# A change to a kernel

A Trainium2 kernel in Tile for eight cores. Each change is traced through the code before it is run; then its result is given, and at the end why.

## The inputs

From the reference program:

~~~python
D_MODEL = 2048
BATCH = 1
SEQ = 256
DEPTH = 1
N_META = 16
MIX_WIDTH = D_MODEL
POOL_WIDTH = MIX_WIDTH // 2
CONV_WIDTH = MIX_WIDTH - POOL_WIDTH
POOL_WINDOWS = (2, 4, 8, 16)
N_POOL_GROUPS = len(POOL_WINDOWS)
POOL_GROUP_DIM = POOL_WIDTH // N_POOL_GROUPS
CONV_HEADS = 8
CONV_KSIZE = 31
IN_WIDTH = POOL_WIDTH + 2 * CONV_WIDTH
PEER_HEADS = 8
PEER_NKEYS = 128
PEER_EXPERTS = PEER_NKEYS * PEER_NKEYS
PEER_QDIM = 256
PEER_HALF = PEER_QDIM // 2
PEER_TOPK = 16
PEER_ROWS = 16
RMS_EPS = 1e-6
LN_EPS = 1e-5
kernel_name = "hymba_pool_conformer_peer_block"
_drawn_inputs = setup_float32
def setup_float32(seed: int = 0) -> dict:
    key = jax.random.key(0)
    ks = jax.random.split(key, 20)
    f32 = jnp.float32
    D, L = D_MODEL, DEPTH
    def nrm(k, shape, scale):
        return jax.random.normal(k, shape, f32) * scale
    return {
        "x": nrm(ks[0], (BATCH, SEQ, D), 1.0),
        "meta_tokens": nrm(ks[1], (N_META, D), 1.0),
        "mix_norm_g": 1.0 + nrm(ks[2], (L, D), 0.02),
        "w_in": nrm(ks[3], (L, D, IN_WIDTH), D ** -0.5),
        "pool_w": nrm(ks[4], (L, N_POOL_GROUPS, POOL_GROUP_DIM, POOL_GROUP_DIM), POOL_GROUP_DIM ** -0.5),
        "pool_scale": 1.0 + nrm(ks[5], (L, POOL_WIDTH), 0.02),
        "conv_dw_w": nrm(ks[6], (L, CONV_KSIZE, CONV_WIDTH), CONV_KSIZE ** -0.5),
        "conv_dw_b": nrm(ks[7], (L, CONV_WIDTH), 0.02),
        "conv_ln_g": 1.0 + nrm(ks[8], (L, CONV_WIDTH), 0.02),
        "conv_ln_b": nrm(ks[9], (L, CONV_WIDTH), 0.02),
        "conv_pw_w": nrm(ks[10], (L, CONV_WIDTH, CONV_WIDTH), CONV_WIDTH ** -0.5),
        "conv_pw_b": nrm(ks[11], (L, CONV_WIDTH), 0.02),
        "w_out": nrm(ks[12], (L, MIX_WIDTH, D), MIX_WIDTH ** -0.5),
        "ffn_norm_g": 1.0 + nrm(ks[13], (L, D), 0.02),
        "peer_wq": nrm(ks[14], (L, D, PEER_HEADS * PEER_QDIM), D ** -0.5),
        "peer_keys": nrm(ks[15], (L, PEER_HEADS, 2, PEER_NKEYS, PEER_HALF), PEER_HALF ** -0.5),
        "peer_down": nrm(ks[16], (L, PEER_EXPERTS, D), D ** -0.5),
        "peer_up": nrm(ks[17], (L, PEER_EXPERTS, D), 0.5),
        "final_norm_g": 1.0 + nrm(ks[18], (D,), 0.02),
    }
def setup_float32(seed=0):
    import zlib
    import numpy as np
    out = dict(_drawn_inputs(seed))
    spreads = {}
    factors = {}
    for name, (base, spread) in spreads.items():
        noise = np.random.default_rng([zlib.crc32(name.encode()), seed]).standard_normal(out[name].shape)
        drawn = base * np.exp(spread * noise) if base else spread * noise
        out[name] = __import__('jax').numpy.asarray(drawn.astype(out[name].dtype))
    for name, factor in factors.items():
        out[name] = (out[name] * factor).astype(out[name].dtype)
    return out
def setup_inputs():
    return {k: jnp.asarray(v).astype(jnp.bfloat16) for k, v in setup_float32(0).items()}
~~~

## The kernel

This version passes the check below. Parts that the changes do not touch are left out, as marked.

~~~python
from contextlib import ExitStack
from concourse import mybir
import concourse.bass as bass
BF = mybir.dt.bfloat16
F32 = mybir.dt.float32
U32 = mybir.dt.uint32
ALU = mybir.AluOpType
AF = mybir.ActivationFunctionType
AX = mybir.AxisListType
X8 = ("core_a", "core_b", "hbm")
RG = [list(range(8))]
P = 128
D = 2048
T = 256
NM = 16
TT = T + NM
RMS_EPS = 1e-6
LN_EPS = 1e-5
NEG = -3.0e38
DEPTH = 3
BY_PE = (0, 1, 2, 3, 4, 5, 8, 9, 14)
RING = 6
def input_shard_spec():
    return {
        "conv_dw_w": (None, None, X8),
        "conv_dw_b": (None, X8),
        "pool_scale": (None, X8),
        "conv_pw_w": (None, None, X8),
        "conv_pw_b": (None, X8),
        "w_out": (None, None, X8),
        "ffn_norm_g": (None, X8),
        "final_norm_g": (X8,),
        "peer_wq": (None, None, X8),
        "peer_keys": (None, X8, None, None, None),
        "peer_down": (None, X8, None),
        "peer_up": (None, X8, None),
    }
def kernel(tc, ins, outs):
    nc = tc.nc
    out = outs[0]
    pid = nc.partition_id()
    grp = pid // 2
    half = pid % 2
    SYNC = mybir.DependencyInfo(mybir.DependencyClass.Sync, mybir.DependencyReason.DATA)
    chain = []
    class Ordered:
        def __init__(self, eng):
            self.eng = eng
        def __getattr__(self, op):
            f = getattr(self.eng, op)
            def call(*args, **kw):
                return tc.keep_in_program_order(f(*args, **kw))
            return call
    pe, dve, act_, pool, sp = (Ordered(e) for e in (nc.tensor, nc.vector, nc.scalar, nc.gpsimd, nc.sync))
    act_.preload_act_table(AF.Silu)
    def load(dst, src, paced=True, after=None):
        i = sp.dma_start(out=dst, in_=src)
        if after is not None:
            tc.add_manual_dep(i.ins, after.ins.name, SYNC, reason="leave the queues to an exchange")
        if paced:
            if len(chain) >= DEPTH:
                tc.add_manual_dep(i.ins, chain[-DEPTH].ins.name, SYNC, reason="pace loads")
            chain.append(i)
        return i
    with tc.sbuf_pool(name="persist", bufs=1) as pp:
        def T1(shape, dt, name):
            return pp.tile(shape, dt, name=name)
        f1 = [T1([P, 8, 130], F32, f"f1_{a}") for a in range(2)]
        b1 = [T1([P, 8, 256], BF, f"b1_{a}") for a in range(2)]
        f3 = [T1([P, 8, 130], F32, f"f3_{a}") for a in range(2)]
        bk = [T1([P, 3, P], BF, f"bk_{a}") for a in range(2)]
        p1 = [T1([P, 130], F32, f"p1_{a}") for a in range(2)]
        p3 = p1
        p2 = [T1([P, 256], BF, f"p2_{a}") for a in range(2)]
        pk = [T1([48, P], BF, f"pk_{a}") for a in range(2)]
        V16 = lambda t: t[:].bitcast(BF)
        dT = T1([P, 8, 2048], F32, "dT")
        dTv = dT[:].rearrange("p k e -> p (k e)").bitcast(BF).rearrange("p (k e two) -> p k e two", k=8, two=2)
        gel = [T1([P, 2048], BF, f"gel{a}") for a in range(2)]
        act = [T1([P, 16, P], BF, f"act{a}") for a in range(2)]
        wq = T1([P, 16, 256], BF, "wq")
        keysT = T1([P, 2, P], F32, "keysT")
        h2t = T1([P, 2, 256], F32, "h2t")
        gfin = T1([P, 256], BF, "gfin")
        rs3 = T1([P, 2], F32, "rs3")
        rsb = [T1([P, P], F32, f"rsb{a}") for a in range(2)]
        ident = T1([P, P], BF, "ident")
        identf = T1([P, P], F32, "identf")
        onesf = T1([P, P], F32, "onesf")
        onesb = T1([P, 1], BF, "onesb")
        iota = T1([P, P], BF, "iota")
        mhalf = T1([P, 4], F32, "mhalf")
        pool.memset(mhalf[:], -0.5)
        def rsqrt(ap, n):
            pool.tensor_tensor(ap, ap, mhalf[:, 0:n], ALU.pow)
        with tc.collective(replica_groups=RG, sems=16,
                           shared_outs=[t[:] for t in f1 + b1 + f3 + bk]) as cc, ExitStack() as ctx:
            sems = list(cc.sems)
            sent = {}
            def gather(dst, src, k, whole=None, form="R p f -> S p R f", sizes=None):
                n = sent[k][1] if k in sent else 0
                n += cc.remote_dma_broadcast_einops(dst, src, remote_sem=sems[k], repeat=form, sizes=sizes)
                sent[k] = whole if whole is not None else [dst], n
            def deal(dst, src, k):
                gather(dst, src, k, form="R (j c) f -> S (R j) c f", sizes={"c": 8, "j": 16})
            def scatter(dst, src, k):
                sent[k] = [dst], cc.remote_dma_broadcast_einops(dst, src, remote_sem=sems[k],
                                                              rearrange="R p S f -> S p R f")
            def arrive(k):
                dst, n = sent[k]
                cc.wait_inc(sems[k], n, acquire=dst)
            tail = ctx.enter_context(ExitStack())
            ptp = tail.enter_context(tc.psum_pool(name="ptp", bufs=2))
            with tc.psum_pool(name="pfl", bufs=2) as pfl, tc.psum_pool(name="pmm", bufs=4) as pmm:
                ring = []
                wqsrc = ins["peer_wq"][0].rearrange("(p k) x -> p k x", k=16)
                dnt = pp.tile([P, RING, 512], F32, name="dnt")
                evac = [0]
                late_loads = []
                first = []
                def slot(n):
                    return first[0][:, n % RING, :] if n < RING or 2 * RING <= n < 3 * RING else dnt[:, n % RING, :]
                def before(n):
                    return n - 2 * RING if n < 4 * RING else n - RING
                def last_read(n):
                    return n | 1 if n // 2 in BY_PE else n
                held = [True]
                evacuated = [None]
                def next_piece(after=None):
                    n = len(ring)
                    if n == 32:
                        return
                    if n // 2 in BY_PE:
                        i, b = n // 2, n % 2
                        load(slot(n).bitcast(BF), ins["peer_down"][0, i * P:(i + 1) * P, b * 1024:(b + 1) * 1024],
                             after=after)
                        ring.append(n)
                        return
                    src = ins["peer_down"][0, n * 64:(n + 1) * 64, :].rearrange("(g e) (q f) -> q e g f", g=2, q=4)
                    dst = slot(n).bitcast(BF).rearrange("p (g f) -> p g f", g=2)
                    for g in range(2):
                        load(dst[:, g], src[:, :, g], g == 1, after=after if g == 0 else None)
                    ring.append(n)
                def fill(cnt, engines="DA", defer=False):
                    todo = []
                    for _ in range(cnt):
                        n = evac[0]
                        if n == 32:
                            break
                        evac[0] += 1
                        src = dst = None
                        if n // 2 in BY_PE:
                            i, b = n // 2, n % 2
                            t = pfl.tile([P, 512], F32, name="tf")[:] if n % 2 else TP()[:].bitcast(F32)
                            both = first[0] if n < RING or 2 * RING <= n < 3 * RING else dnt
                            pairs = both[:, 2 * i % RING:2 * i % RING + 2, :].rearrange("p s f -> p (s f)")
                            pairs = pairs.rearrange("p (r c) -> p c r", c=8)
                            for k in range(4):
                                pe.transpose(t[:, k * P:(k + 1) * P], pairs[:, b * 4 + k], identf[:])
                            src = t.rearrange("p (k e) -> p k e", k=4)
                            dst = dT[:, b * 4:(b + 1) * 4, i * P:(i + 1) * P]
                        todo.append((n, src, dst, engines[n % len(engines)]))
                        if not defer:
                            drain(todo)
                    return todo
                def drain(todo):
                    while todo:
                        n, src, dst, eng = todo.pop(0)
                        if src is not None:
                            mark = act_.copy(dst, src) if eng == "A" else dve.tensor_copy(dst, src)
                        for g in range(2 if src is None else 0):
                            src = slot(n)[:, g * 256:(g + 1) * 256].rearrange("p (h j c) -> p c h j", h=2, c=8)
                            e = n * 64 + g * 32
                            mark = dve.transpose(out=dT[:, :, e:e + 32].rearrange("p c (h j) -> p c h j", h=2), in_=src)
                        while not held[0] and len(ring) < 32 and last_read(before(len(ring))) <= n:
                            next_piece()
                        if late_loads:
                            late_loads[0](2 if len(ring) < 32 else 4)
                        evacuated[0] = mark
                def MM():
                    return pmm.tile([P, 512], F32, name="mm")
                def TP():
                    return ptp.tile([P, 1024], BF, name="tp")
                hg = lambda a, k: V16(f3[a])[:, k // 2, (k % 2) * P:(k % 2 + 1) * P]
                def scores_q(a):
                    arrive(4 + a)
                    st3 = MM()
                    pe.matmul(st3[:, 0:1], f1[a][0:8, 0, 0:P], onesf[0:8, 0:1], start=True, stop=True)
                    dve.tensor_scalar(rs3[:, a:a + 1], st3[:, 0:1], 1.0 / D, RMS_EPS, ALU.mult, ALU.add)
                    rsqrt(rs3[:, a:a + 1], 1)
                    qT = pp.tile([P, 2, P], F32, name="qT")
                    pq = MM()
                    for q in range(2):
                        for k in range(16):
                            pe.matmul(pq[:, q * P:(q + 1) * P], wq[:, k, q * P:(q + 1) * P], hg(a, k),
                                             start=(k == 0), stop=(k == 15))
                    act_.copy(qT[:], pq[:, 0:256].rearrange("p (a b) -> p a b", a=2))
                    return qT
                def scores_s(a, qT):
                    s = pp.tile([P, 2, P], F32, name="s")
                    ps = MM()
                    for q in range(2):
                        pe.matmul(ps[:, q * P:(q + 1) * P], qT[:, q, :], keysT[:, q, :], start=True, stop=True)
                    act_.activation(s[:], ps[:, 0:256].rearrange("p (q n) -> p q n", q=2), AF.Copy,
                                         scale=rs3[:, a:a + 1])
                    return s
                def top16(vals, idx, src, tmp):
                    dve.max(out=vals[:, 0:8], in_=src)
                    dve.match_replace(tmp, vals[:, 0:8], src, NEG)
                    dve.max(out=vals[:, 8:16], in_=tmp)
                    dve.max_index(idx[:, 0:8], vals[:, 0:8], src)
                    dve.max_index(idx[:, 8:16], vals[:, 8:16], tmp)
# ... lines 213 to 215 left out
                work = T1([P, 256], F32, "work")
                def lists(a, s):
                    s2 = work[:].rearrange("p (q n) -> p q n", q=2)
                    for q in range(2):
                        top16(v[a][:, q], vi[a][:, q], s[:, q], s2[:, q])
# ... lines 221 to 223 left out
                def route_top(a):
                    cand = pp.tile([P, 256], F32, name="cand")
                    cand2 = work
                    dve.tensor_tensor(cand[:].rearrange("p (i j) -> p i j", i=16),
                                      v[a][:, 0, :].unsqueeze(2).to_broadcast([P, 16, 16]),
                                      v[a][:, 1, :].unsqueeze(1).to_broadcast([P, 16, 16]), ALU.add)
                    top16(tv[a][:], pos[a][:], cand[:], cand2[:])
                    nm = T1([P, 1], F32, f"nm{a}")
                    dve.tensor_scalar(nm[:], tv[a][:, 0:1], -0.5, None, ALU.mult)
                    return nm
# ... lines 234 to 257 left out
                def send_routes(a, t=None):
                    t = TP() if t is None else t
                    pe.transpose(t[0:48, 0:P], pack[a][:].rearrange("p v k -> p (v k)"), ident[:])
                    dve.tensor_copy(pk[a][:], t[0:48, 0:P])
                    n = 0
                    for w in range(3):
                        n += cc.remote_dma_broadcast_einops(bk[a][:, w, :], pk[a][w * 16:(w + 1) * 16, :],
                                                            remote_sem=sems[6 + a], repeat="R k t -> S (R k) t")
                    sent[6 + a] = [bk[a][:]], n
                GSs = wq[:].rearrange("p (a s h) t -> p a s (h t)", a=2, s=8)
                def gates_mine(a):
                    arrive(6 + a)
                    mine = T1([P, 3, 16], F32, f"mine{a}")
                    dve.tensor_copy(mine[:], bk[a][:, :, bass.ds(pid * 16, 16)])
                    return mine
                def gates_build(a, mine, t4):
                    A = pp.tile([P, 4, P], BF, name="A")
                    B = pp.tile([P, 4, P], BF, name="B")
                    for u in range(4):
                        tt = t4 * 4 + u
                        dve.tensor_scalar(A[:, u, :], iota[:], mine[:, 0, tt:tt + 1], mine[:, 2, tt:tt + 1],
                                          ALU.is_equal, ALU.mult)
                        (dve if u < 2 else pool).tensor_scalar(B[:, u, :], iota[:], mine[:, 1, tt:tt + 1], None,
                                                              ALU.is_equal)
                    return a, t4, A, B
                def gates(built, psum=MM):
                    a, t4, A, B = built
                    GSv = GSs[:, a].rearrange("p s (i t) -> p s i t", t=16)
                    pg = psum()
                    for u in range(4):
                        pe.matmul(pg[:, u * P:(u + 1) * P], B[:, u, :], A[:, u, :], start=True, stop=True)
                    act_.copy(GSv[:, :, :, t4 * 4:(t4 + 1) * 4].rearrange("p s i u -> p u s i"),
                              pg[:].rearrange("p (u s i) -> p u s i", u=4, s=8))
                def send_gates(a):
                    scatter(V16(f1[a])[:, :, 0:256], GSs[:, a], 8 + a)
                def hidden(a, j, ph=None):
                    us = (2, 3) if ph is not None else (0, 1)
                    ph = MM() if ph is None else ph
                    for u in us:
                        i = j * 4 + u
                        for k in range(16):
                            pe.matmul(ph[:, u * P:(u + 1) * P], dTv[:, k // 2, i * P:(i + 1) * P, k % 2], hg(a, k),
                                      start=(k == 0), stop=(k == 15))
                    return ph
                def gelu(a, j, ph):
                    pv = ph[:].rearrange("p (i t) -> p i t", i=4)
                    dve.tensor_tensor(pv, pv, rsb[a][:].unsqueeze(1).to_broadcast([P, 4, P]), ALU.mult)
                    act_.activation(gel[a][:, j * 512:(j + 1) * 512], ph[:], AF.Gelu)
                def spread_rs(a):
                    dgr = pp.tile([P, P], F32, name="dgr")
                    dve.tensor_scalar(dgr[:], identf[:], rs3[:, a:a + 1], None, ALU.mult)
                    pb = MM()
                    pe.matmul(pb[:, 0:P], onesf[:], dgr[:], start=True, stop=True)
                    act_.copy(rsb[a][:], pb[:, 0:P])
                def gated(a, h):
                    if h == 0:
                        arrive(8 + a)
                    G = V16(f1[a])[:, :, 0:256].rearrange("p r (i t) -> p i r t", t=16)
                    s = slice(h * 4, h * 4 + 4)
                    dve.tensor_tensor(
                        act[a][:, s].rearrange("p i (r t) -> p i r t", t=16),
                        gel[a][:, h * 512:(h + 1) * 512].rearrange("p (i r t) -> p i r t", i=4, t=16),
                        G[:, s], ALU.mult)
                with tc.sbuf_pool(name="early", bufs=1) as ep:
                    def E1(shape, dt, name):
                        return ep.tile(shape, dt, name=name)
                    junk = E1([P, 256], BF, "junk")
                    dve.memset(junk[:], 0.0)
                    def warm(n):
                        t = MM()
                        for _ in range(n):
                            pe.matmul(t[:, 0:256], junk[:, 0:P], junk[:], start=True, stop=True)
                    warm(15)
                    spare = lambda k: dT[:, k, 1024:2048].bitcast(BF)
# ... lines 332 to 350 left out
                    def small_loads():
                        for r0, n, ap in ((0, 8, ins["conv_ln_g"][0]), (8, 8, ins["conv_ln_b"][0]),
                                          (16, 1, ins["pool_scale"][0]), (17, 1, ins["conv_pw_b"][0]),
                                          (18, 2, ins["ffn_norm_g"][0].rearrange("(p two) -> two p", two=2))):
                            pool.dma_start(out=vr2[r0:r0 + n, :], in_=rows(ap, n))
                        pool.dma_start(out=gfin[:], in_=ins["final_norm_g"][:].unsqueeze(0).to_broadcast([P, 256]))
# ... lines 357 to 367 left out
                    pool.memset(onesf[:], 1.0)
                    pool.affine_select(out=identf[:], in_=onesf[:], compare_op=ALU.is_equal, fill=0.0, base=0,
                                            pattern=[[-1, P]], channel_multiplier=1)
                    pool.tensor_copy(ident[:], identf[:])
                    pool.memset(onesb[:], 1.0)
                    pool.iota(iota[:], pattern=[[1, P]], base=0, channel_multiplier=0,
                                   allow_small_or_imprecise_dtypes=True)
                    sel8 = E1([P, NM], F32, "sel8")
                    pool.memset(sel8[:], 1.0)
                    pool.affine_select(out=sel8[:], in_=sel8[:], compare_op=ALU.is_ge, fill=0.0, base=0,
                                            pattern=[[-8, NM]], channel_multiplier=1)
                    pool.affine_select(out=sel8[:], in_=sel8[:], compare_op=ALU.is_ge, fill=0.0, base=7,
                                            pattern=[[8, NM]], channel_multiplier=-1)
                    inv = E1([P, 4], F32, "inv")
# ... lines 382 to 388 left out
                    V = lambda c: vcol[:, c:c + 1]
# ... lines 390 to 396 left out
                    def stats(a):
                        if a == 0:
                            act_.activation(gel[1][:, 0:256], mt2[:], AF.Square, accum_out=ssq[:, 2:3])
                            pm_ = MM()
                            pe.matmul(pm_[0:NM, 0:1], sel8[:], ssq[:, 2:3], start=True, stop=True)
                            dve.tensor_scalar(rc[0:NM, 2:3], pm_[0:NM, 0:1], 1.0 / D, RMS_EPS, ALU.mult, ALU.add)
                            dve.tensor_scalar(rc[:, 0:1], ssq[:, 0:1], 1.0 / D, RMS_EPS, ALU.mult, ALU.add)
                            pool.tensor_tensor(rc[:, 0:3:2], rc[:, 0:3:2], mhalf[:, 0:2], ALU.pow)
                        else:
                            dve.tensor_scalar(rc[:, 1:2], ssq[:, 1:2], 1.0 / D, RMS_EPS, ALU.mult, ALU.add)
                            rsqrt(rc[:, 1:2], 1)
                    def spread(a):
                        if a == 0:
                            dve.tensor_scalar(dg[0:NM, 0:NM], identf[0:NM, 0:NM], rc[0:NM, 2:3], None, ALU.mult)
                        c0, c1 = (0, NM + P) if a == 0 else (NM + P, TT)
                        dve.tensor_scalar(dg[:, c1 - P:c1], identf[:], rc[:, a:a + 1], None, ALU.mult)
                        prs = MM()
                        pe.matmul(prs[:, 0:c1 - c0], onesf[:], dg[:, c0:c1], start=True, stop=True)
                        def end():
                            dve.tensor_copy(rstd[:, c0:c1], prs[:, 0:c1 - c0])
                        return end
# ... lines 418 to 455 left out
                    def taps(eng, k0, k1):
                        for k in range(k0, k1):
                            eng.tensor_scalar(diag[:, k, :], ident[:], V(16 + k), 0.5, ALU.mult, ALU.mult)
# ... lines 459 to 470 left out
                    S = E1([P, 4, TT], F32, "S")
                    sq = E1([P, T], BF, "sq")
                    pool.memset(glu[:, 0:30], 0.0)
                    def span(a):
                        return (0, NM + P) if a == 0 else (NM + P, TT)
                    def proj(a, j):
                        c0, c1 = span(a)
                        pj = MM()
                        for k in range(16):
                            pe.matmul(pj[:, 0:c1 - c0], win[j][:, k, :], xT[:, k, c0:c1], start=(k == 0), stop=(k == 15))
                        return pj[:, 0:c1 - c0]
                    def gated_in(a, pa, pg):
                        c0, c1 = span(a)
                        dve.tensor_tensor(xgn[:, c0:c1], pg, rstd[:, c0:c1], ALU.mult)
                        act_.activation(th[:, c0:c1], xgn[:, c0:c1], AF.Tanh, scale=0.5)
                        dve.tensor_tensor(xan[:, c0:c1], pa, rstd[:, c0:c1], ALU.mult)
                    def gated_out(a):
                        c0, c1 = span(a)
                        dve.scalar_tensor_tensor(glu[:, 30 + c0:30 + c1], th[:, c0:c1], 1.0, xan[:, c0:c1],
                                                 ALU.add, ALU.mult)
# ... lines 491 to 503 left out
                    def pooled_end(a):
                        t0 = NM + a * P
                        dve.scalar_tensor_tensor(
                            V16(p1[a])[:, 0:P], S[:, bass.ds(grp, 1), t0:t0 + P].rearrange("p o t -> p (o t)"),
                            isel[:], xp[:, t0:t0 + P], ALU.mult, ALU.subtract)
                        gather(f1[a][:, :, 0:64], p1[a][:, 0:64], a)
                    def conv(a, k0=0, k1=31, pcv=None):
                        t0 = NM + a * P
                        pcv = MM() if pcv is None else pcv
                        for k in range(k0, k1):
                            pe.matmul(pcv[:, 0:P], diag[:, k, :], glu[:, t0 + k:t0 + k + P],
                                      start=(k == 0), stop=(k == 30))
                        return pcv
                    def send_conv_begin(a, pcv):
                        pv = V16(p1[a])[:, P:2 * P]
                        act_.activation(pv, pcv[:, 0:P], AF.Identity, bias=V(47))
                        act_.activation(sq[:, a * P:(a + 1) * P], pcv[:, 0:P], AF.Square, bias=V(47))
                        def end():
                            pst = MM()
                            pe.matmul(pst[:, 0:1], pv, onesb[:], start=True, stop=True)
                            pe.matmul(pst[:, 1:2], sq[:, a * P:(a + 1) * P], onesb[:], start=True, stop=True)
                            dve.tensor_copy(p1[a][:, 128:130], pst[:, 0:2])
                            gather(f1[a][:, :, 64:130], p1[a][:, 64:130], a, [f1[a][:]])
                        return end
                    xres = E1([P, 2, T], BF, "xres")
                    def own_vectors():
                        tps = TP()
                        pe.transpose(tps[:, 0:20], vr2[:], ident[0:20, 0:20])
                        dve.tensor_copy(vcol[:, 48:68], tps[:, 0:20])
                    def own_tables():
                        t = TP()
                        for q in range(2):
                            pe.transpose(t[:, q * P:(q + 1) * P], keyt[:, q, :], ident[:])
                        act_.copy(keysT[:], t[:, 0:256].rearrange("p (a b) -> p a b", a=2))
                        t = TP()
                        for dt in range(2):
                            for a in range(2):
                                pe.transpose(t[:, (dt * 2 + a) * P:(dt * 2 + a + 1) * P],
                                                    xo[:, a, dt:256:2], ident[:])
                        dve.tensor_copy(xres[:], t[:, 0:512].rearrange("p (a b) -> p a b", a=2))
                    def mix_stats(a):
                        arrive(a)
                        st = E1([P, 2], F32, f"st{a}")
                        dve.tensor_reduce(st[:], f1[a][:, :, 128:130].rearrange("p r s -> p s r"), AX.X, ALU.add)
                        mu = E1([P, 2], F32, f"mu{a}")
                        m2 = E1([P, 1], F32, f"m2{a}")
                        dve.tensor_scalar(mu[:], st[:], 1.0 / 1024, None, ALU.mult)
                        dve.scalar_tensor_tensor(m2[:], mu[:, 0:1], mu[:, 0:1], mu[:, 1:2], ALU.mult, ALU.subtract)
                        dve.tensor_scalar(mu[:, 1:2], m2[:], -1.0, LN_EPS, ALU.mult, ALU.add)
                        rsqrt(mu[:, 1:2], 1)
                        dg2 = E1([P, 2, P], F32, f"dg2{a}")
                        poolg = E1([P, 2, P], BF, f"poolg{a}")
                        dve.tensor_scalar(dg2[:, 0, :], identf[:], mu[:, 0:1], None, ALU.mult)
                        dve.tensor_copy(poolg[:], V16(f1[a])[:, bass.ds(grp * 2, 2), 0:P])
                        return poolg, dg2, mu
                    def mix_scale(st):
                        dve.tensor_scalar(st[1][:, 1, :], identf[:], st[2][:, 1:2], None, ALU.mult)
                    def mix_bcast(a, st):
                        poolg, dg2, _ = st
                        pbc = MM()
                        pe.matmul(pbc[:, 0:256], onesf[:], dg2[:].rearrange("p a b -> p (a b)"), start=True, stop=True)
                        return poolg, pbc
                    def mix_pool(a, st):
                        pya = MM()
                        for j in range(2):
                            pe.matmul(pya[:, 0:P], pwl[:, j, :], st[0][:, j, :], start=(j == 0), stop=(j == 1))
                        act_.activation(p2[a][:, 0:P], pya[:, 0:P], AF.Copy, scale=V(64))
                        gather(b1[a][:, :, 0:P], p2[a][:, 0:P], 2 + a)
                    def mix_norm(a, st, r0, rn):
                        fb = V16(f1[a])[:, :, P:2 * P]
                        lnb = st[1][:, 0:256].rearrange("p (a b) -> p a b", a=2)
                        z = act[a][:].rearrange("p a b -> p (a b)").bitcast(F32).rearrange("p (r t) -> p r t", r=8)
                        cvn = gel[a][:, 0:1024].rearrange("p (r t) -> p r t", r=8)
                        r = slice(r0, r0 + rn)
                        dve.tensor_tensor(z[:, r], fb[:, r], lnb[:, 0:1, :].to_broadcast([P, rn, P]), ALU.subtract)
                        dve.tensor_tensor(z[:, r], z[:, r], lnb[:, 1:2, :].to_broadcast([P, rn, P]), ALU.mult)
                        for rr in range(r0, r0 + rn):
                            act_.activation(cvn[:, rr], z[:, rr], AF.Silu, scale=V(48 + rr), bias=V(56 + rr))
                        return cvn
                    def mix_out(a, cvn):
                        pyb = MM()
                        for k in range(8):
                            pe.matmul(pyb[:, 0:P], pww[:, k, :], cvn[:, k, :], start=(k == 0), stop=(k == 7))
                        dve.tensor_scalar(p2[a][:, P:2 * P], pyb[:, 0:P], V(65), None, ALU.add)
                        gather(b1[a][:, :, P:2 * P], p2[a][:, P:2 * P], 2 + a, [b1[a][:]])
                    xa0 = proj(0, 1)
                    spread(0)()
                    taps(dve, 20, 27)
                    small_loads()
                    warm(2)
                    xg0 = proj(0, 2)
                    gated_in(0, xa0, xg0)
                    taps(dve, 27, 29)
                    gated_out(0)
                    taps(dve, 29, 31)
                    xp0 = proj(0, 0)
                    pcv0 = conv(0)
                    end0 = send_conv_begin(0, pcv0)
                    act_.activation(gel[0][:, 0:D], xt[1], AF.Square, accum_out=ssq[:, 1:2])
                    pooled(0, xp0, dve)
                    mark = transposes(1, end0)
                    for n in range(1, 8):
                        if n == 6:
                            for q in range(4):
                                load(wo[:, 4 * q:4 * q + 4], wosrc[:, 4 * q:4 * q + 4])
                        next_piece(mark if n == 1 else None)
                    own_vectors()
                    xa1 = proj(1, 1)
                    warm(3)
                    spread1 = spread(1)
                    xg1 = proj(1, 2)
                    h2own = E1([P, 2, T], F32, "h2own")
                    sqh = E1([P, 2, T], BF, "sqh")
                    def project(a, pieces, middle=None):
                        arrive(2 + a)
                        cs = slice(a * P, (a + 1) * P)
                        pv = V16(p3[a])
                        for dt in range(2):
                            ph = MM()
                            h2 = ph[:, 0:P]
                            pe.matmul(h2, ident[:], xres[:, dt, cs], start=True, stop=False)
                            for k in range(16):
                                rhs = b1[a][:, k, 0:P] if k < 8 else b1[a][:, k - 8, P:2 * P]
                                pe.matmul(h2, wo[:, k, dt:256:2], rhs, start=False, stop=(k == 15))
                            dve.tensor_scalar(pv[:, dt * P:(dt + 1) * P], h2, V(66 + dt), None, ALU.mult)
                            act_.activation(sqh[:, dt, cs], h2, AF.Square)
                            if dt == 0:
                                deal(f3[a][:, :, 0:64], p3[a][:, 0:64], 4 + a)
                                if middle:
                                    middle()
                            act_.copy(h2own[:, dt, cs], h2)
                        fill(pieces, "A")
                        deal(f3[a][:, :, 64:128], p3[a][:, 64:128], 4 + a)
                        pst = MM()
                        for dt in range(2):
                            pe.matmul(pst[0:1, 0:P], onesb[:], sqh[:, dt, cs], start=(dt == 0), stop=(dt == 1))
                        row = p2[a][0:1, :].bitcast(F32)
                        dve.tensor_copy(row, pst[0:1, 0:P])
                        gather(f1[a][0:8, 0, 0:P], row, 4 + a, [f3[a][:], f1[a][:]], form="R p f -> S (R p) f")
                    def residual(a):
                        cs = slice(a * P, (a + 1) * P)
                        pr = MM()
                        for dt in range(2):
                            pe.transpose(pr[:, dt * P:(dt + 1) * P], h2own[:, dt, cs], identf[:])
                        act_.copy(h2t[:, a, :].rearrange("p (c two) -> p two c", two=2),
                                  pr[:, 0:256].rearrange("p (two c) -> p two c", two=2))
                    mix0 = mix_stats(0)
                    spread1()
                    mix_scale(mix0)
                    mix0 = mix_bcast(0, mix0)
                    gated_in(1, xa1, xg1)
                    mix_pool(0, mix0)
                    xp1 = proj(1, 0)
                    cvn0 = mix_norm(0, mix0, 0, 2)
                    mix_norm(0, mix0, 2, 2)
                    gated_out(1)
                    pooled(1, xp1, pool)
                    mix_norm(0, mix0, 4, 4)
                    pooled_end(1)
                    pcv1 = conv(1)
                    todo = fill(2, "D", True)
                    drain(todo[:1])
                    mix_out(0, cvn0)
                    end1 = send_conv_begin(1, pcv1)
                    end1()
                    drain(todo[1:])
                    for q in range(4):
                        load(wq[:, 4 * q:4 * q + 4], wqsrc[:, 4 * q:4 * q + 4], after=evacuated[0] if q == 0 else None)
                    while len(ring) < 2 * RING + 2:
                        next_piece()
                    held[0] = False
                    own_tables()
                    fill(3, "AD")
                    fill(1, "A")
                    mix1 = mix_stats(1)
                    project(0, 1, lambda: mix_scale(mix1))
                    mix1 = mix_bcast(1, mix1)
                    residual(0)
                    mix_pool(1, mix1)
                    cvn1 = mix_norm(1, mix1, 0, 2)
                    mix_norm(1, mix1, 2, 2)
                    mix_norm(1, mix1, 4, 4)
                    todo = fill(1, "D", True)
                    warm(5)
                    q0 = scores_q(0)
                    todo += fill(2, "AD", True)
                    mix_out(1, cvn1)
                    s0 = scores_s(0, q0)
                    spread_rs(0)
                    drain(todo)
                    act_.preload_act_table(AF.Gelu)
                    lists(0, s0)
                    h00 = hidden(0, 0)
                    project(1, 2)
                    fill(2)
                    hidden(0, 0, h00)
                    fill(2)
                    fill(2, "A")
                    gelu(0, 0, h00)
                    residual(1)
                    fill(2, "A")
                    fill(2)
                with tc.sbuf_pool(name="late", bufs=1, reuse_waits="tile") as lp:
                    def L1(shape, dt, name):
                        return lp.tile(shape, dt, name=name)
                    ups = [L1([P, D], BF, f"up{i}") for i in range(16)]
                    up_pieces = iter([(i, b) for i in range(16) for b in range(2)])
                    def load_ups(n):
                        for _ in range(n):
                            i, b = next(up_pieces, (None, None))
                            if i is not None:
                                load(ups[i][:, b * 1024:(b + 1) * 1024],
                                     ins["peer_up"][0, i * P:(i + 1) * P, b * 1024:(b + 1) * 1024])
                    late_loads.append(load_ups)
                    load_ups(8)
                    q1 = scores_q(1)
                    s1 = scores_s(1, q1)
                    route(0, route_top(0))
                    h01 = hidden(0, 1)
                    hidden(0, 1, h01)
                    h10 = hidden(1, 0)
                    send_routes(0)
                    spread_rs(1)
                    gelu(0, 1, h01)
                    hidden(1, 0, h10)
                    fill(2)
                    gelu(1, 0, h10)
                    h11 = hidden(1, 1)
                    hidden(1, 1, h11)
                    lists(1, s1)
                    fill(2)
                    gelu(1, 1, h11)
                    h02 = hidden(0, 2)
                    mine0 = gates_mine(0)
                    g = gates_build(0, mine0, 0)
                    hidden(0, 2, h02)
                    gates(g)
                    g = gates_build(0, mine0, 1)
                    fill(2)
                    gelu(0, 2, h02)
                    h12 = hidden(1, 2)
                    gates(g)
                    g = gates_build(0, mine0, 2)
                    hidden(1, 2, h12)
                    gates(g)
                    g = gates_build(0, mine0, 3)
                    gelu(1, 2, h12)
                    fill(2, "A")
                    gates(g)
                    send_gates(0)
                    fill(2)
                    h03 = hidden(0, 3)
                    nm1 = route_top(1)
                    hidden(0, 3, h03)
                    gelu(0, 3, h03)
                    h13 = hidden(1, 3)
                    for h in range(4):
                        gated(0, h)
                    hidden(1, 3, h13)
                    gelu(1, 3, h13)
                    route(1, nm1)
                    load_ups(32)
                    fin = [act[a][:].rearrange("p i t -> p (i t)") for a in range(2)]
            tail.close()
            with tc.psum_pool(name="pup", bufs=8, reuse_waits="tile") as pu:
                def U():
                    return pu.tile([P, 512], F32, name="u", tag="u")
                acc = [[U() for c in range(4)]]
                pgs = [U() for _ in range(2)]
                acc.append([U() for c in range(4)])
                by4 = lambda t: t[:].rearrange("p (s d) -> p s d", s=4)
                def up(a, i0, i1, cs=range(4)):
                    for i in range(i0, i1):
                        for c in cs:
                            rhs = ups[i][:].rearrange("p (s two d) -> p two s d", s=8, two=2)[:, c // 2, c % 2 * 4:c % 2 * 4 + 4]
                            if a == 0:
                                rhs = ups[i][:, c * 512:(c + 1) * 512]
                            pe.matmul(by4(acc[a][c]) if a else acc[a][c][:], act[a][:, i, :], rhs,
                                      start=(i == 0), stop=(i == 15))
                def evacuate(a, cs):
                    for c in cs:
                        if c % 2:
                            act_.copy(gel[a][:, c * 512:(c + 1) * 512], acc[a][c][:])
                        else:
                            dve.tensor_copy(gel[a][:, c * 512:(c + 1) * 512], acc[a][c][:])
                def partials(h):
                    if h == 0:
                        evacuate(1, (0, 1))
                    else:
                        act_.copy(gel[1][:, 1024:1536], acc[1][2][:])
                        dve.tensor_copy(gel[1][:, 1536:1792], acc[1][3][:, 0:256])
                        act_.copy(gel[1][:, 1792:2048], acc[1][3][:, 256:512])
                    scatter(b1[1][:, :, h * P:(h + 1) * P],
                            gel[1][:, h * 1024:(h + 1) * 1024].rearrange("p (s d) -> p s d", s=8), 11 + 3 * h)
                def summed(a, k, c0, c1, sums, scaled):
                    arrive(k)
                    psm = U()
                    for r in range(8):
                        pe.matmul(psm[:, 0:c1 - c0], ident[:], b1[a][:, r, c0:c1], start=(r == 0), stop=(r == 7))
                    h2 = h2t[:, a, c0:c1]
                    dve.tensor_tensor(h2, psm[:, 0:c1 - c0], h2, ALU.add)
                    act_.activation(gel[0][:, 0:c1 - c0], h2, AF.Square, accum_out=sums)
                    dve.tensor_tensor(scaled, h2, gfin[:, c0:c1], ALU.mult)
                def combine0():
                    summed(0, 10, 0, 256, p3[0][:, 128:129], V16(p3[0])[:, 0:256])
                    gather(f3[0][:, :, 0:129], p3[0][:, 0:129], 12)
                def combine(h):
                    c = 65 * h
                    summed(1, 11 + 3 * h, h * P, h * P + P, p3[1][:, c + 64:c + 65], V16(p3[1])[:, 2 * c:2 * c + P])
                    gather(f3[1][:, :, c:c + 65], p3[1][:, c:c + 65], 13 + 2 * h)
                def total(a, k, col, name):
                    arrive(k)
                    st = pp.tile([P, 1], F32, name=name)
                    dve.tensor_reduce(st[:], f3[a][:, :, col:col + 1].rearrange("p r s -> p s r"), AX.X, ALU.add)
                    return st
                def store(a, eng, issue, r0, r1, st):
                    if a == 0:
                        src = V16(f3[0])[:, r0:r1, 0:256]
                        dst = fin[0][:, r0 * 256:r1 * 256].rearrange("p (r d) -> p r d", d=256)
                    else:
                        src = V16(f3[1])[:, r0:r1].rearrange("p r (h x) -> p r h x", h=2)[:, :, :, 0:P]
                        dst = fin[1][:, r0 * 256:r1 * 256].rearrange("p (r h d) -> p r h d", h=2, d=P)
                    if eng is act_:
                        act_.activation(dst, src, AF.Copy, scale=st[:])
                    else:
                        dve.tensor_scalar(dst, src, st[:], None, ALU.mult)
                    issue.dma_start(out=out[0, a * P:(a + 1) * P, r0 * 256:r1 * 256], in_=fin[a][:, r0 * 256:r1 * 256])
                up(0, 0, 4)
                send_routes(1, pgs[0][:].bitcast(BF))
                up(0, 4, 8)
                mine1 = gates_mine(1)
                for t4 in range(4):
                    g = gates_build(1, mine1, t4)
                    up(0, 8 + t4, 9 + t4)
                    gates(g, lambda: pgs[t4 % 2])
                send_gates(1)
                up(0, 12, 16)
                for h in range(4):
                    gated(1, h)
                evacuate(0, range(4))
                scatter(b1[0][:], gel[0][:].rearrange("p (s d) -> p s d", s=8), 10)
                up(1, 0, 16, (0, 1))
                partials(0)
                combine0()
                up(1, 0, 6, (2, 3))
                combine(0)
                up(1, 6, 16, (2,))
                up(1, 6, 16, (3,))
                st = total(0, 12, 128, "st90")
                dve.tensor_scalar(st[:], st[:], 1.0 / D, RMS_EPS, ALU.mult, ALU.add)
                rsqrt(st[:], 1)
                store(0, dve, sp, 0, 4, st)
                store(0, act_, act_, 4, 8, st)
                st0 = total(1, 13, 64, "st91")
                dve.tensor_scalar(st0[:], st0[:], 1.0 / D, RMS_EPS, ALU.mult, ALU.add)
                partials(1)
                idle = U()
                for _ in range(14):
                    pe.matmul(idle[:, 0:256], ident[:], act[1][:, 0:2, :].rearrange("p i t -> p (i t)"), start=True, stop=True)
                combine(1)
                st = total(1, 15, 129, "st92")
                dve.tensor_scalar(st[:], st[:], 1.0 / D, st0[:], ALU.mult, ALU.add)
                rsqrt(st[:], 1)
                store(1, dve, sp, 0, 2, st)
                store(1, act_, act_, 6, 8, st)
                store(1, dve, sp, 2, 6, st)
~~~

## The check

Each version is built for the chip and then run in the instruction-level simulator with its race detector on. The run must end, and the outputs must be finite and agree with the reference within bounds. A version can fail by a data race, a semaphore race, a deadlock, NaN or inf, wrong values, a read of memory that it has not written, or a refusal by the build. The simulator fills memory that was never written with NaN and refuses most reads of bytes that still belong to an earlier tile. Tile gives a tile its slot at its first write; tiles of one tag take their slots in the order in which the code first writes them, while other ready work may be reordered; a deadlock over slots is found when the kernel is built.

## Change 1, to the kernel above

~~~diff
--- before.py
+++ after.py
@@ -18,7 +18,7 @@
 LN_EPS = 1e-5
 NEG = -3.0e38
 DEPTH = 3
-BY_PE = (0, 1, 2, 3, 4, 5, 8, 9, 14)
+BY_PE = (0, 1, 2, 3, 8)
 RING = 6
 def input_shard_spec():
     return {
@@ -686,23 +686,22 @@
                     todo = fill(1, "D", True)
                     warm(5)
                     q0 = scores_q(0)
-                    todo += fill(2, "AD", True)
                     mix_out(1, cvn1)
                     s0 = scores_s(0, q0)
                     spread_rs(0)
                     drain(todo)
+                    fill(4)
                     act_.preload_act_table(AF.Gelu)
+                    h00 = hidden(0, 0)
+                    project(1, 0)
                     lists(0, s0)
-                    h00 = hidden(0, 0)
-                    project(1, 2)
                     fill(2)
                     hidden(0, 0, h00)
                     fill(2)
                     fill(2, "A")
                     gelu(0, 0, h00)
                     residual(1)
-                    fill(2, "A")
-                    fill(2)
+                    fill(4)
                 with tc.sbuf_pool(name="late", bufs=1, reuse_waits="tile") as lp:
                     def L1(shape, dt, name):
                         return lp.tile(shape, dt, name=name)
@@ -729,32 +728,31 @@
                     fill(2)
                     gelu(1, 0, h10)
                     h11 = hidden(1, 1)
-                    hidden(1, 1, h11)
-                    lists(1, s1)
-                    fill(2)
-                    gelu(1, 1, h11)
-                    h02 = hidden(0, 2)
                     mine0 = gates_mine(0)
                     g = gates_build(0, mine0, 0)
+                    hidden(1, 1, h11)
+                    gates(g)
+                    g = gates_build(0, mine0, 1)
+                    gelu(1, 1, h11)
+                    fill(2)
+                    h02 = hidden(0, 2)
+                    gates(g)
+                    g = gates_build(0, mine0, 2)
                     hidden(0, 2, h02)
                     gates(g)
-                    g = gates_build(0, mine0, 1)
+                    g = gates_build(0, mine0, 3)
                     fill(2)
                     gelu(0, 2, h02)
                     h12 = hidden(1, 2)
                     gates(g)
-                    g = gates_build(0, mine0, 2)
+                    send_gates(0)
                     hidden(1, 2, h12)
-                    gates(g)
-                    g = gates_build(0, mine0, 3)
+                    fill(4)
                     gelu(1, 2, h12)
-                    fill(2, "A")
-                    gates(g)
-                    send_gates(0)
-                    fill(2)
                     h03 = hidden(0, 3)
+                    lists(1, s1)
+                    hidden(0, 3, h03)
                     nm1 = route_top(1)
-                    hidden(0, 3, h03)
                     gelu(0, 3, h03)
                     h13 = hidden(1, 3)
                     for h in range(4):
~~~

### Trace

1. The diff, hunk by hunk.
- `BY_PE` becomes `(0, 1, 2, 3, 8)`. Row blocks 4, 5, 9, 14 (pieces 8-11, 18, 19, 28, 29) leave the PE path, touching load format, `dnt` slots, `TP`/`tf` PSUM tiles and `last_read`.
- Early tail: `todo += fill(2, "AD", True)` goes, `fill(4)` follows `drain(todo)`, `project(1, 2)` becomes `project(1, 0)` and precedes `lists(0, s0)`, and the last fills merge into `fill(4)`.
- Late part: `gates_mine(0)`, the gate builds and `send_gates(0)` move earlier; `lists(1, s1)` and `route_top(1)` move later; fills are regrouped. This touches `A`, `B`, `mm`, `wq` through `GSs`, `work`, semaphores 6 and 8, and `f1[0]`.

2. Do loader and consumer agree on format? `next_piece`, `fill` and `last_read` all test `n // 2 in BY_PE`. Piece 8 now loads `q e g f` in two DMAs, and `drain` transposes it into columns 512-575, c = 0..7. Output partition 32q+hj holds pair (32q+hj)*8+c. The PE form `"p (r c) -> p c r"` puts pair r*8+c on partition r, so the layouts match. Pieces 28, 29 write columns 1792-1919; each block has both its pieces, so no gap stays in `dT`.

3. Can a ring slot be overwritten before its reader? Loads reach 14 pieces before `held[0] = False`. Evacuating 3 adds 14, 15; 5 adds 16, 17; 7 adds 18, 19.
- Evacuating 8 adds 20, since `last_read(8)` is now 8; slot 20 % 6 = 2 is piece 8's `dnt` slot, read by the transposes just issued. Then 9, 10, 11 add 21, 22, 23.
- Evacuating 18 adds 24 (`before(24)` = 18), and so on to 23 adding 29; 24 and 25 add 30 and 31.

Every piece is loaded ahead of its fill. Block 8 needs 16 and 17 together, both loaded at 5. Reuse follows the reads in program order.

4. Are the fill totals enough? 2+3+1+1+1 gives 8 at `drain(todo)`. `fill(4)` gives 12, then 14, 16, 18, and `fill(4)` gives 22, as before.
- `hidden(0, 0)` reads pieces 0-3, then 4-7: piece 7 is drained before it.
- `hidden(0, 1)` and `hidden(1, 1)` need up to 15; 22 are done.
- Late fills give 24, 26, 28, and `fill(4)` gives 32. `h02` needs 16-23 and comes after 26. `h03` needs 24-31 and follows `fill(4)`.

The last trip closes with exactly 32.

5. Does early reuse survive? `spare` covers `dT` columns 1024 up, written from piece 16. Piece 16 still comes after `project(1, 0)` and `hidden(0, 0, h00)`, as the sixth pair of the old order did. Pieces 12-17, held in `first[0]`, are all read before the early pool ends at 22. Where `first` lies is in left-out lines, but its readers and writers keep this order.

6. Can PSUM slots deadlock? Across `project(1, 0)` only `h00` stays live, beside `ph` and `pst`, against `bufs=4`. The late `mm` order is h11, pg, h02, pg, pg, h12, pg, h03, h13. `gelu(1, 1, h11)` waits on DVE behind build 1, which waits for the first `gates` on PE; that matmul waits on build 0 and earlier work, not on this `gelu`. `h02` on PE needs one free slot of four with h11 and pg live. The deferred list now holds one `tf`. No cycle forms.

7. Single-buffered tiles. `A`/`B` are rebuilt each time after `gates(g)` is issued for the former pair: 0, 1, 2, 3 in turn. `s` is taken by `s1` only after `lists(0, s0)`, which still lies in the early part. In the printed lines `work` goes lists(0), route_top(0), lists(1), route_top(1). `GSs` overwrites `wq` after `scores_q(1)` has read it.

8. Could earlier gates land on a peer's live `f1[0]`? A sender passes `arrive(6)` only after every core's `send_routes(0)`, whose routes derive through `rs3` from the `f1[0]` read in `scores_q(0)`; `mix_norm(0)` reads lie further back through the exchanges. `send_routes(0)` precedes `gates_mine(0)`, and `gated(0, 0)`'s `arrive(8)` follows `send_gates(0)`. Each semaphore is waited on once.

9. `project(1, 0)` before `lists(0, s0)`: its `arrive(3)` needs only `mix_out(1)`, printed earlier on all cores. `fill(0, "A")` does nothing. Its k=5 row overwrites `f1[1]` only after all peers' `mix_norm(1)` results have arrived.

10. Operands: DVE transposes run in 32×32 blocks from SBUF to SBUF, which the Trainium skill gives for VectorE; slices of the other blocks already have these shapes. No tile grows.

11. Weighing. No fault was found. The riskiest access is `h03` reading pieces 24-31, closed by the `fill(4)` before it; next is the slot reuse at 20 and 24, closed by `last_read(before(len(ring))) <= n`. The left-out lines (pooled, route, transposes) are untouched. The forecast is a pass.

Verdict before the run: it passes the check (chance of passing: 88 in 100).

### Result

The version passed the check.

## Why change 1 passed

A near version read memory that it had not written, or went out of bounds:

~~~text
concourse.bass_interp.WorkerFailure: Worker process crashed during simulation: 1 (exit code 1), 2 (exit code 1), 3 (exit code 1), 4 (exit code 1), 5 (exit code 1), 6 (exit code 1), 7 (exit code 1), 8 (exit code 1)
Worker 1 raised RuntimeError: Attempt to read data for sbuf tensor dT_119 (id: 20) accessed memory that's partially uninitialized
(The other workers' errors are in this exception's `raised`, and on stderr.)
~~~

From that version to this one:

~~~diff
--- before.py
+++ after.py
@@ -735,4 +735,5 @@
                     g = gates_build(0, mine0, 1)
                     gelu(1, 1, h11)
+                    fill(2)
                     h02 = hidden(0, 2)
                     gates(g)
~~~

The place most easily broken is the fill count. Two pieces make one row block of 128 columns of `dT`, and `hidden` reads four blocks for each `j`, so both pieces of a block must be drained before that block is read, and all 32 before the last block is. That rule comes from the code. The printed calls leave 22 done at the end of the early part. Late, after `hidden(1, 0, h10)` the count is 24. The `fill(2)` before `h02` makes 26, the next `fill(2)` 28, and `fill(4)` 32, before `h03 = hidden(0, 3)`.

The near version lacks only the `fill(2)` after `gelu(1, 1, h11)`. Its counts run 24, 26, 30. `h02` still finds pieces 16 to 23, but pieces 30 and 31, columns 1920 to 2047, are never evacuated. Block 15 is read by `hidden(0, 3, h03)`, so that is likely the read behind "sbuf tensor dT_119 ... partially uninitialized"; the message does not name the instruction. `spare` is a view of `dT` from column 1024 up; its uses are in lines left out.

Ring reuse holds too: `last_read(before(len(ring))) <= n` follows the shorter `BY_PE`.

On a chip. No chip run of this version is shown, and a pass in the simulator leaves that open.

The trace in hindsight. Step 4 decided it: its late counts 24, 26, 28, 32 hold, and with one `fill(2)` fewer the last is 30, as in the near version, whose run failed.

Step 9 is false in "`arrive(3)` needs only `mix_out(1)`": `mix_pool(1)` also gathers on `2 + a`, semaphore 3; it too is printed before `project(1, 0)`, so the conclusion stands. Step 5 is false in "the sixth pair": pieces 16 and 17 are the ninth pair. Step 8 is wrong to let a sender pass `arrive(6)`: the call only declares a count and holds no engine. The order it needs comes from the data, since `mine0` reads the acquired `bk[0]` and the gates sent from `GSs` are built from `mine0`, so the conclusion stands.

The result settles the slot, ring and semaphore doubts of steps 3, 6, 7 and 8 for the simulator. Step 5 rested on left-out lines for where `first` and the `spare` readers lie.

To carry over. When a change regroups calls that fill a buffer piece by piece, recount the running total at each reader, and check that the last reader finds every piece, here 32.
